# A change to a kernel

A Trainium2 kernel in Tile. Each change is traced through the code before it is run; then its result is given, and at the end why.

## The inputs

From the reference program:

~~~python
D_MODEL = 1024
BATCH = 1
SEQ = 256
DEPTH = 2
SGU_CHUNK = 128
SGU_GROUPS = 4
SGU_WIDTH = 512
SGU_GROUP_W = SGU_WIDTH // SGU_GROUPS
SSM_WIDTH = 512
SSM_GROUP = 16
SSM_GROUPS = SSM_WIDTH // SSM_GROUP
SSM_STATE = 64
DT_MIN = 0.001
DT_MAX = 0.1
ATT_HEADS = 8
HEAD_DIM = 64
ATT_WIDTH = ATT_HEADS * HEAD_DIM
MOBA_BLOCK = 256
MOBA_TOPK = 3
Q_CHUNK = 128
N_BRANCH = 3
IN_COLS = 2 * SGU_WIDTH + SSM_WIDTH + 3 * ATT_WIDTH + N_BRANCH * D_MODEL
D_FF = -(-8 * D_MODEL // (3 * 256)) * 256
DN_ALPHA = (2 * DEPTH) ** 0.25
DN_BETA = (8 * DEPTH) ** -0.25
LN_EPS = 1e-5
NEG_INF = -1e30
kernel_name = "gated_hybrid_gmlp_s5_moba_deepnorm"
~~~

The reference program's inputs, by name, type and shape:

~~~text
x: float32 [1, 256, 1024]
w_in: float32 [2, 1024, 6144]
sgu_ln_g: float32 [2, 512]
sgu_ln_b: float32 [2, 512]
sgu_w: float32 [2, 4, 128, 128]
sgu_b: float32 [2, 4, 128]
ssm_lambda_re: float32 [2, 32, 64]
ssm_lambda_im: float32 [2, 32, 64]
ssm_log_dt: float32 [2, 32]
ssm_b_re: float32 [2, 32, 64, 16]
ssm_b_im: float32 [2, 32, 64, 16]
ssm_c_re: float32 [2, 32, 16, 64]
ssm_c_im: float32 [2, 32, 16, 64]
ssm_d: float32 [2, 512]
glu_w: float32 [2, 512, 512]
glu_b: float32 [2, 512]
w_branch_a: float32 [2, 512, 1024]
w_branch_b: float32 [2, 512, 1024]
w_branch_c: float32 [2, 512, 1024]
w_out: float32 [2, 1024, 1024]
ln1_g: float32 [2, 1024]
ln1_b: float32 [2, 1024]
ffn_w1: float32 [2, 1024, 2816]
ffn_w3: float32 [2, 1024, 2816]
ffn_w2: float32 [2, 2816, 1024]
ln2_g: float32 [2, 1024]
ln2_b: float32 [2, 1024]
~~~

## The kernel

This version passes the check below. Parts that the changes do not touch are left out, as marked.

~~~python
import math
from collections import deque
from contextlib import ExitStack
import concourse.bass as bass
import concourse.tile as tile
from concourse import mybir
from concourse._compat import with_exitstack
from concourse.masks import make_identity
F32 = mybir.dt.float32
F32R = mybir.dt.float32r
I32 = mybir.dt.int32
AF = mybir.ActivationFunctionType
OP = mybir.AluOpType
AX = mybir.AxisListType
P = 128
D = 1024
S = 256
DEPTH = 2
KD = D // P
FFT = 22
ALPHA = (2 * DEPTH) ** 0.25
EPS = 1e-5
GC = 0.044715
GS = math.sqrt(2.0 / math.pi)
# ... lines 25 to 40 stand in the diff
    plan += [("in_as", 3072 + D + 512 * c, q) for c in range(2) for q in range(4)]
    plan += [("glu", m, 0) for m in range(2)]
# ... lines 43 to 59 stand in the diff
class Weights:
    def __init__(self, nc, pool, wts):
        self.nc, self.pool, self.wts = nc, pool, wts
        self.n = DEPTH * NPC
        self.raw, self.split = {}, {}
        self.nr = self.ns = self.at = 0
    def _raw(self, upto):
        while self.nr < min(upto, self.n):
            t = self.pool.tile([P, 1024], F32, tag="raw", name=f"raw{self.nr}", bufs=RAW)
            self.nc.sync.dma_start(t, self.wts[self.nr])
            self.raw[self.nr] = t
            self.nr += 1
    def _split(self, upto):
        nc = self.nc
        while self.ns < min(upto, self.n):
            i = self.ns
            self._raw(i + 1)
            t = self.raw.pop(i)
# ... lines 78 to 84 stand in the diff
            self._raw(i + 1 + LOOK_RAW)
    def get(self, what):
        assert PLAN[self.at % NPC][0] == what, (PLAN[self.at % NPC], what)
        self._split(self.at + 1 + LOOK_SP)
        r = self.split.pop(self.at)
        self.at += 1
        return r
@with_exitstack
def tile_hybrid_trunk(ctx: ExitStack, tc: tile.TileContext, x, xt, wts, prm, sbc, sgw, sgb, lng, sgl, out):
    nc = tc.nc
    V, A, G, T_ = nc.vector, nc.scalar, nc.gpsimd, nc.tensor
# ... lines 96 to 109 stand in the diff
    prs = cp.tile([P, 56 * DEPTH], F32, name="prs")
    nc.sync.dma_start(prs, prm)
    xtmp = [wp.tile([P, 1024], F32, tag="raw", name=f"xt{i}", bufs=RAW) for i in range(2)]
    for t in range(2):
        nc.sync.dma_start(xtmp[t], xt[t])
    W._raw(2)
    ident = cp.tile([P, P], F32, name="ident")
    make_identity(nc, ident)
    dist = cp.tile([P, 384], F32, name="dist")
    G.iota(dist[:, 0:128], pattern=[[-1, 128]], base=0, channel_multiplier=1, allow_small_or_imprecise_dtypes=True)
    G.iota(dist[:, 128:384], pattern=[[-1, 256]], base=128, channel_multiplier=1, allow_small_or_imprecise_dtypes=True)
    G.affine_select(dist[:, 0:128], dist[:, 0:128], pattern=[[-1, 128]], compare_op=OP.is_ge, fill=BIG,
                    base=0, channel_multiplier=1)
    G.affine_select(dist[:, 128:384], dist[:, 128:384], pattern=[[-1, 256]], compare_op=OP.is_ge, fill=BIG,
# ... lines 124 to 126 left out
    def split_x(src, t, k0):
        hi = xT[:, 0, k0:k0 + 4, t * P:(t + 1) * P]
        A.activation(hi, src, AF.Copy)
        V.tensor_tensor(xT[:, 1, k0:k0 + 4, t * P:(t + 1) * P], src, hi.bitcast(F32), OP.subtract)
# ... lines 131 to 133 left out
    W._split(2)
    for t in range(2):
        nc.sync.dma_start(xres[t], x[t])
    NS = DEPTH * 16
    par = {n: cp.tile([P, NS], F32, name="par_" + n) for n in ("r", "c", "s", "cr", "ci")}
    d_half = cp.tile([P, 4 * DEPTH], F32, name="d_half")
    gb_half = cp.tile([P, 4 * DEPTH], F32, name="gb_half")
    def ssm_params():
# ... lines 142 to 144 left out
        scr = work("gq", name="scr", bufs=3)
# ... lines 146 to 152 left out
        ta, tb, tcc, td, te, dt, th, em, two, sn = (free.pop() for _ in range(10))
        ti = free.pop().bitcast(I32)
        magic = 12582912.0
        def horner(o, z, cs):
            ts(o, z, cs[0], OP.mult)
            for c in cs[1:]:
                stt(o, o, c, z, OP.add, OP.mult)
        def exp_parts(z):
            ts(ta, z, 89.0, OP.min, -104.0, OP.max)
            ts(tb, ta, 1.0 / math.log(2.0), OP.mult, magic, OP.add)
            ts(tb, tb, magic, OP.subtract)
            stt(ta, tb, -0.693359375, ta, OP.mult, OP.add)
            stt(ta, tb, 2.12194440e-4, ta, OP.mult, OP.add)
            horner(em, ta, [1.0 / math.factorial(k) for k in range(8, 0, -1)])
            ts(tb, tb, 128.0, OP.min, -127.0, OP.max)
            ts(ti, tb, 127.0, OP.add, 8388608.0, OP.mult)
            return ti.bitcast(F32)
        two = exp_parts(ldt)
        stt(dt, em, 1.0, two, OP.add, OP.mult)
# ... lines 172 to 174 left out
        stt(par["r"], em, 1.0, two, OP.add, OP.mult)
        tt(em, em, two, OP.mult)
        stt(em, two, 1.0, em, OP.subtract, OP.add)
        ts(ta, th, 0.5, OP.mult)
        ts(tb, ta, 1.0 / math.pi, OP.mult, magic, OP.add)
        ts(tb, tb, magic, OP.subtract)
        for c in (3.140625, 9.67502593994140625e-4, 1.509957990978376432e-7):
            stt(ta, tb, -c, ta, OP.mult, OP.add)
# ... lines 183 to 185 left out
        stt(sn, sn, 1.0, ta, OP.add, OP.mult)
        horner(td, tb, [(-1) ** k / f(2 * k) for k in range(8, 0, -1)])
        stt(td, td, 1.0, sn, OP.add, OP.mult)
        ts(par["s"], td, 2.0, OP.mult)
        stt(sn, sn, -2.0, sn, OP.mult, OP.mult)
        ts(par["c"], sn, 1.0, OP.add)
        tt(em, em, par["c"], OP.mult)
        tt(em, em, sn, OP.add)
# ... lines 194 to 196 left out
        tt(ta, ta, tb, OP.add)
        V.reciprocal(te, ta)
        tt(ta, em, lre, OP.mult)
        tt(tb, td, lim, OP.mult)
        tt(ta, ta, tb, OP.add)
        tt(par["cr"], ta, te, OP.mult)
        tt(ta, td, lre, OP.mult)
        tt(tb, em, lim, OP.mult)
        tt(ta, ta, tb, OP.subtract)
        tt(par["ci"], ta, te, OP.mult)
    ssm_params()
    cpad = cp.tile([P, 2, 16, 32], F32, name="cpad")
    G.memset(cpad, 0.0)
    def mm(o, l, r, start, stop):
        T_.matmul(o, l, r, start=start, stop=stop, skip_group_check=True)
    def mm3(o, wh, wl, ah, al, start, stop, w_moves):
        prods = ((wh, ah), (wh, al), (wl, ah))
# ... lines 214 to 225 stand in the diff
            h, l = pcs[q]
            for kk in range(2):
                k = 2 * q + kk
                mm3(outs[t], h[:, 512 * kk:512 * kk + 512], l[:, 512 * kk:512 * kk + 512],
                    lhs(0, k, t), lhs(1, k, t), k == 0, k == ktiles - 1, True)
        if order == "kt":
            for q in range(npc):
# ... lines 233 to 244 stand in the diff
        return xT[:, part, k, t * P:(t + 1) * P]
    def w_stationary(what, o):
        h, l = W.get(what)
        for k in range(KD):
            mm3(o, h[:, P * k:P * k + P], l[:, P * k:P * k + P], xT[:, 0, k, :], xT[:, 1, k, :],
                k == 0, k == KD - 1, False)
        tick()
    def gelu2(o, src, half=False):
        shp = list(src.shape)
        sqv = work("gq", name="gq", bufs=3)[:, :math.prod(shp[1:])]
        if len(shp) == 3:
            sqv = sqv.rearrange("p (a b) -> p a b", a=shp[1])
        A.activation(sqv, src, AF.Square, scale=math.sqrt(GC * (4 if half else 1)))
# ... lines 258 to 280 stand in the diff
            V.scalar_tensor_tensor(y[:, c], y[:, c], rs, gb[1][:, c], OP.mult, OP.add)
            if last:
# ... lines 283 to 289 stand in the diff
    def bcast(dst, src, n):
        nc.sync.dma_start(dst, bass.AP(tensor=src.tensor, offset=src.offset, ap=[[0, P], [1, n]]))
    def br_tiles(name):
        return [sp.tile([P, 4, S], F32R, tag="br" + s, name=name + s, bufs=2) for s in "hl"]
    def ssm_prep(l):
        bst = work("tg", name="bst", bufs=4).rearrange("p (c i h) -> p c i h", c=2, i=16)
        nc.sync.dma_start(bst.rearrange("p c i h -> p (c i h)"), sbc[l, 0])
        cst = work("tg", name="cst", bufs=4).rearrange("p (c i h) -> p c i h", c=2, i=16)
        nc.sync.dma_start(cst.rearrange("p c i h -> p (c i h)"), sbc[l, 1])
        bb = sp.tile([P, 2, 16, 32], F32, tag="kT", name="bb")
        G.memset(bb, 0.0)
        bq = work("gq", (P, 2, 16, 16), name="bq", bufs=3)
        lc = slice(16 * l, 16 * l + 16)
        bc = {n: par[n][:, lc].unsqueeze(2).to_broadcast([P, 16, 16]) for n in ("cr", "ci")}
        for c in range(2):
            G.tensor_tensor(bq[:, 0], bst[:, 0], bc["cr" if c == 0 else "ci"], OP.mult)
            G.tensor_tensor(bq[:, 1], bst[:, 1], bc["ci" if c == 0 else "cr"], OP.mult)
            for q in range(2):
                pr = slice(64 * q, 64 * q + 64)
                G.tensor_tensor(bb[pr, c, :, 16 * q:16 * q + 16], bq[pr, 0], bq[pr, 1],
                                OP.subtract if c == 0 else OP.add)
        tab = sp.tile([P, 16, 2, P], F32, tag="tab", name="tab")
# ... lines 312 to 314 left out
        while m < P:
            w = min(16, 256 // m)
            for i in range(0, 16, w):
                ii = slice(i, i + w)
                cm = tab[:, ii, 0:1, m - 1:m].to_broadcast([P, w, 2, m])
                sm = tab[:, ii, 1:2, m - 1:m].to_broadcast([P, w, 2, m])
                n = tab[:, ii, :, m:2 * m]
                u = sp.tile([P, 512], F32, tag="tabt", name="tabt", bufs=1)[:, :w * 2 * m]
                u = u.rearrange("p (i c t) -> p i c t", i=w, c=2)
                E = V if l == 0 and (i // w) % 2 == 0 else G
                E.tensor_tensor(u, tab[:, ii, :, 0:m], sm, OP.mult)
                E.tensor_tensor(n, tab[:, ii, :, 0:m], cm, OP.mult)
                E.tensor_tensor(n[:, :, 0], n[:, :, 0], u[:, :, 1], OP.subtract)
                E.tensor_tensor(n[:, :, 1], n[:, :, 1], u[:, :, 0], OP.add)
            m *= 2
        for c in range(2):
            for q in range(2):
                G.tensor_scalar(cpad[64 * q:64 * q + 64, c, :, 16 * q:16 * q + 16], cst[64 * q:64 * q + 64, c],
                                0.5 if c == 0 else -0.5, None, OP.mult)
# ... lines 334 to 340 stand in the diff
                V.tensor_tensor(bt[1][:, c], b, bt[0][:, c].bitcast(F32), OP.subtract)
# ... lines 342 to 347 stand in the diff
        sg_b = work("tg", name="sg_b", bufs=4)
        bcast(sg_g, sgl[l, 0], 512)
        bcast(sg_b, sgl[l, 1], 512)
        wtr = sp.tile([P, 4, P], F32, tag="wtr", name="wtr")
        nc.sync.dma_start(wtr, sgw[l])
        G.affine_select(wtr, wtr, pattern=[[0, 4], [1, P]], compare_op=OP.is_ge, fill=0.0,
# ... lines 354 to 367 stand in the diff
            A.activation(uh, b, AF.Copy)
            V.tensor_tensor(uT[1][:, 2 * m2:2 * m2 + 2, :], b, uh.bitcast(F32), OP.subtract)
        bt = b_transpose()
        zt = br_tiles("z")
        zf = sp.tile([P, 4, S], F32, tag="zf", name="zf")
        ss = {}
# ... lines 374 to 380 stand in the diff
            cs = [tab[:, i, c, :].unsqueeze(1).unsqueeze(1).to_broadcast([P, 2, 2, P]) for c in range(2)]
            a1 = work("sa", (P, 2, 2, P))
            a2 = work("sb", (P, 2, 2, P))
            v = work("sv", (P, 2, 2, P))
            b = b.rearrange("p c (h s) -> p c h s", h=2)
            V.tensor_tensor(a1, b, cs[0], OP.mult)
            V.tensor_tensor(a2, b, cs[1], OP.mult)
            G.tensor_tensor(v[:, 0], a1[:, 0], a2[:, 1], OP.add)
            G.tensor_tensor(v[:, 1], a1[:, 1], a2[:, 0], OP.subtract)
            ss[i] = (cs, v)
        def ssm_scan(i):
            cs, v = ss[i]
            g = work("sg", (P, 2, 2, P), bufs=1)
            rb = par["r"][:, 16 * l + i:16 * l + i + 1].to_broadcast([P, P])
            for c in range(2):
                V.tensor_tensor_scan(g[:, c, 0], rb, v[:, c, 0], 0.0, OP.mult, OP.add)
            ini = sp.tile([P, 2, 2], F32, tag="ini", name="ini", bufs=2)
            e = g[:, :, 0, P - 1]
            V.tensor_scalar(ini[:, 0], e, tab[:, i, 1, P - 1:P], None, OP.mult)
            V.scalar_tensor_tensor(ini[:, 1, 0:1], e[:, 0:1], tab[:, i, 0, P - 1:P], ini[:, 0, 1:2], OP.mult, OP.subtract)
            V.scalar_tensor_tensor(ini[:, 1, 1:2], e[:, 1:2], tab[:, i, 0, P - 1:P], ini[:, 0, 0:1], OP.mult, OP.add)
            for c in range(2):
                V.tensor_tensor_scan(g[:, c, 1], rb, v[:, c, 1], ini[:, 1, c:c + 1], OP.mult, OP.add)
            a1 = work("sa", (P, 2, 2, P))
            a2 = work("sb", (P, 2, 2, P))
            h = work("sv", (P, 2, 2, P))
            V.tensor_tensor(a1, g, cs[0], OP.mult)
            V.tensor_tensor(a2, g, cs[1], OP.mult)
            G.tensor_tensor(h[:, 0], a1[:, 0], a2[:, 1], OP.subtract)
            G.tensor_tensor(h[:, 1], a1[:, 1], a2[:, 0], OP.add)
            ss[i] = h
        ys = {}
        def ssm_y(i):
# ... lines 414 to 420 stand in the diff
                          tile_position=(0, 32 * r))
            if r == 3:
                xh = work("gx", (P, S), bufs=1)
                dd = d_half[:, 4 * l + j:4 * l + j + 1]
                V.scalar_tensor_tensor(xh, uT[0][:, j, :].bitcast(F32), dd, ys[j][:, 0:S], OP.mult, OP.add)
                V.scalar_tensor_tensor(xh, uT[1][:, j, :].bitcast(F32), dd, xh, OP.mult, OP.add)
# ... lines 427 to 446 stand in the diff
        brc = br_tiles("brc")
        at, atp = {}, {}
# ... lines 449 to 455 stand in the diff
            V.scalar_tensor_tensor(sc, dist, -(2.0 ** -(h + 1)), b[:, 0:384], OP.mult, OP.add)
            st = sp.tile([P, 3, 2], F32, tag="ast", name="ast", bufs=2)
            seg = [sc[:, 0:128], sc[:, 128:384]]
            for i in range(2):
                V.tensor_reduce(st[:, 0, i:i + 1], seg[i], AX.X, OP.max, negate=True)
            for i in range(2):
                A.activation(seg[i], seg[i], AF.Exp, bias=st[:, 0, i:i + 1], accum_out=st[:, 1, i:i + 1])
            V.reciprocal(st[:, 2], st[:, 1])
            for i in range(2):
                G.tensor_scalar(seg[i], seg[i], st[:, 2, i:i + 1], None, OP.mult)
            at[h] = sc
# ... lines 467 to 479 stand in the diff
            T_.matmul(po[:, 0:256], vt[0][:, hc], pt[:, 0:256], start=True, stop=False, skip_group_check=True,
                      tile_position=tp)
            T_.matmul(po[:, 128:256], vt[1][:, hc], pt[:, 256:384], start=False, stop=True, skip_group_check=True,
                      tile_position=tp)
# ... lines 484 to 538 stand in the diff
                A.activation(g, pg[t], AF.Tanh, scale=0.5)
                tg.append(g)
            return tg
        def merge(t, c, tg, ps, first):
            cc = slice(512 * c, 512 * c + 512)
            if first:
                V.scalar_tensor_tensor(merged[t][:, cc], tg, 1.0, ps, OP.add, OP.mult)
            else:
                V.scalar_tensor_tensor(tg, tg, 1.0, ps, OP.add, OP.mult)
# ... lines 548 to 571 stand in the diff
                    mm3(b[:, m, :], h_[:, c0:c0 + P], l_[:, c0:c0 + P], zt[0][:, k, :], zt[1][:, k, :],
                        k == 0, k == 3, False)
            t = work("gq", (P, 2, S), name="gl", bufs=3)
            for m in range(2):
                mi = 2 * m2 + m
                A.activation(t[:, m], b[:, m], AF.Tanh, scale=0.5, bias=gb_half[:, 4 * l + mi:4 * l + mi + 1])
            mc = slice(2 * m2, 2 * m2 + 2)
# ... lines 579 to 621 stand in the diff
        for i in range(2):
            bcast(gb2[i], lng[l, 1, i], D)
        def swi(o, p1, p3):
            t = work("sa", name="swt")
            V_in = t.rearrange("p (a b) -> p a b", a=p1.shape[1]) if len(p1.shape) == 3 else t
            A.activation(V_in, p1, AF.Tanh, scale=0.5)
            V.scalar_tensor_tensor(V_in, V_in, 1.0, p1, OP.add, OP.mult)
            V.tensor_tensor(o, V_in, p3, OP.mult)
        hT = {}
# ... lines 631 to 639 stand in the diff
            hh = work("sb", name="hh")
# ... lines 641 to 668 stand in the diff
            if i % 2 == 0:
                hc = br_tiles("hc")
            hh = work("sb", (P, 2, S), name="hh2")
            swi(hh, pp[0], pp[1])
            s = slice(2 * (i % 2), 2 * (i % 2) + 2)
            A.activation(hc[0][:, s, :], hh, AF.Copy, scale=0.5)
# ... lines 675 to 695 stand in the diff
    a = {k: np.asarray(v) for k, v in inp.items()}
    f = np.float32
    r = {}
    x = a["x"][0]
    r["x"] = np.ascontiguousarray(x.reshape(2, P, D))
    r["xt"] = np.ascontiguousarray(x.reshape(2, P, KD, P).transpose(0, 3, 2, 1).reshape(2, P, D))
    wts = np.empty((DEPTH * NPC, P, 1024), f)
    n = 0
    def act_st(w, c, q):
        return w[256 * q:256 * q + 256, c:c + 512].reshape(2, P, 512).transpose(1, 0, 2).reshape(P, 1024)
    def w_st(w, c):
        return w[:, c:c + P].reshape(-1, P, P).transpose(1, 0, 2).reshape(P, -1)
    for l in range(DEPTH):
        for what, c, q in PLAN:
            if what == "in_as":
                v = act_st(a["w_in"][l], c, q)
            elif what == "in_ws":
                v = w_st(a["w_in"][l], c)
            elif what in ("bra", "brb", "brc"):
                v = act_st(a["w_branch_" + what[2]][l], c, q)
            elif what == "glu":
                v = np.concatenate([w_st(a["glu_w"][l], P * (2 * c + m)) for m in range(2)], 1)
            elif what == "out":
                v = act_st(a["w_out"][l], c, q)
            elif what in ("w1as", "w3as"):
                v = act_st(a["ffn_" + what[:2]][l], c, q)
            elif what in ("w1", "w3"):
                v = w_st(a["ffn_" + what][l], P * c)
# ... lines 724 to 728 left out
    def states(z):
        return z.reshape(DEPTH, 16, P).transpose(2, 0, 1).reshape(P, DEPTH * 16)
    def chans(z):
        return z.reshape(DEPTH, 4, P).transpose(2, 0, 1).reshape(P, DEPTH * 4)
# ... lines 733 to 735 left out
    b = np.stack([a["ssm_b_re"], a["ssm_b_im"]], 1).reshape(DEPTH, 2, 16, P, 16).transpose(0, 3, 1, 2, 4)
    c = np.stack([a["ssm_c_re"], a["ssm_c_im"]], 1).reshape(DEPTH, 2, 16, 2, 16, 64)
    c = c.transpose(0, 3, 5, 1, 2, 4).reshape(DEPTH, P, 2, 16, 16)
    r["sbc"] = np.ascontiguousarray(np.stack([b, c], 1).reshape(DEPTH, 2, P, 512))
    r["sgw"] = np.ascontiguousarray(a["sgu_w"].transpose(0, 3, 1, 2))
    r["sgb"] = np.ascontiguousarray(a["sgu_b"].reshape(DEPTH, 512))
# ... lines 742 to 745 left out
def kernel(**inputs):
# ... lines 747 to 753 left out
    for name in _ARGS:
        v = data[name]
        arrays[f"in_{name}_dram"] = v
        args.append(nc.dram_tensor(f"in_{name}_dram", v.shape, _mybir.dt.from_np(v.dtype), kind="ExternalInput").ap())
    args.append(nc.dram_tensor("out_0_dram", (S, D), _mybir.dt.float32, kind="ExternalOutput").ap())
# ... lines 759 to 761 left out
    return r.results[0]["out_0_dram"].reshape(1, S, D)
~~~

## The check

Each version is built for the chip and then run in the instruction-level simulator with its race detector on. The run must end, and the outputs must be finite and agree with the reference within bounds. A version can fail by a data race, a semaphore race, a deadlock, NaN or inf, wrong values, a read of memory that it has not written, or a refusal by the build. The simulator fills memory that was never written with NaN and refuses most reads of bytes that still belong to an earlier tile. Tile gives a tile its slot at its first write; tiles of one tag take their slots in the order in which the code first writes them, while other ready work may be reordered; a deadlock over slots is found when the kernel is built. The race detector takes semaphore waits and drains, with what follows from them, as order. Queue order serves between TensorE's matmuls and transposes, except in the row-tile case below; on another engine it does not order a compute instruction's write after an earlier compute instruction's read, whatever the distance. It also counts as data races, when nothing orders them, two engines on one PSUM bank and 32-partition quadrant, reads included; two matmuls from different row tiles of one tiling mode into one bank and quadrant; and two Pool instructions in which different Q7 cores both read or both write the same 16 partitions, the cores being counted from each operand's start partition. A wait on an engine's compute instruction covers its earlier compute instructions. Most reads of SBUF or PSUM bytes last written under another tensor's name are refused, padding included.

## Change 1, to the kernel above

~~~diff
--- before.py
+++ after.py
@@ -25,16 +25,23 @@
 BIG = 2.56e32
 RAW, NSP = 4, 6
 LOOK_RAW, LOOK_SP = 4, 2
-POOL_LO = 0
+SSM_AT, SSM_STEP = 8, 2.7
+ATT_AT, ATT_STEP, ATT_LAG = 24, 1.7, 1.5
+ON_POOL = (2, 3, 72, 73)
+MANUAL = True
+W2_STEP = (3, 2, 2, 2, 2, 2, 2, 2, 1)
+def on_pool(i):
+    i %= NPC
+    return i in ON_POOL or 8 <= i < 56 and i % 3 == 2
 def piece_plan():
     plan = []
     plan += [("in_as", 2560, q) for q in range(4)]
     plan += [("in_ws", 1024 + P * m, 0) for m in range(4)]
+    plan += [("in_as", 512, q) for q in range(4)]
+    plan += [("in_ws", P * m, 0) for m in range(4)]
     plan += [("in_ws", 2048 + P * m, 0) for m in range(4)]
     plan += [("in_ws", 1536 + P * m, 0) for m in range(4)]
-    plan += [("in_as", 512, q) for q in range(4)]
-    plan += [("in_ws", P * m, 0) for m in range(4)]
-    for b in (2, 0):
+    for b in (0, 2):
         for c in range(2):
             plan += [("in_as", 3072 + b * D + 512 * c, q) for q in range(4)]
             plan += [("br" + "abc"[b], 512 * c, q) for q in range(2)]
@@ -43,17 +50,13 @@
     plan += [("brb", 512 * c, q) for c in range(2) for q in range(2)]
     plan += [("out", 512 * c, q) for c in range(2) for q in range(4)]
     plan += [("w1as", 0, q) for q in range(4)] + [("w3as", 0, q) for q in range(4)]
-    w2next = 0
+    done = 0
     for i in range(9):
         m = 4 + 2 * i
         plan += [("w1", m, 0), ("w1", m + 1, 0), ("w3", m, 0), ("w3", m + 1, 0)]
-        if i == 0:
-            plan += [("w2", kk, 0) for kk in range(4)]
-            w2next = 4
-        else:
-            plan += [("w2", kk, 0) for kk in range(w2next, w2next + 2)]
-            w2next += 2
-    plan += [("w2", kk, 0) for kk in range(w2next, FFT)]
+        plan += [("w2", kk, 0) for kk in range(done, done + W2_STEP[i])]
+        done += W2_STEP[i]
+    plan += [("w2", kk, 0) for kk in range(done, FFT)]
     return plan
 PLAN = piece_plan()
 NPC = len(PLAN)
@@ -78,7 +81,7 @@
             hi = self.pool.tile([P, 1024], F32R, tag="whi", name=f"whi{i}", bufs=NSP)
             lo = self.pool.tile([P, 1024], F32R, tag="wlo", name=f"wlo{i}", bufs=NSP)
             nc.scalar.activation(hi, t, AF.Copy)
-            eng = nc.gpsimd if POOL_LO and i % POOL_LO == POOL_LO - 1 else nc.vector
+            eng = nc.gpsimd if on_pool(i) else nc.vector
             eng.tensor_tensor(lo, t, hi.bitcast(F32), OP.subtract)
             self.split[i] = (hi, lo)
             self.ns += 1
@@ -96,14 +99,18 @@
     cp = ctx.enter_context(tc.tile_pool(name="cp", bufs=1))
     wp = ctx.enter_context(tc.tile_pool(name="wp", bufs=1))
     sp = ctx.enter_context(tc.tile_pool(name="sp", bufs=1))
-    ps_acc = ctx.enter_context(tc.tile_pool(name="psacc", bufs=4, space=bass.MemoryType.PSUM))
-    ps_mm = ctx.enter_context(tc.tile_pool(name="psmm", bufs=4, space=bass.MemoryType.PSUM))
+    psum = ctx.enter_context(tc.tile_pool(name="pp", bufs=1, space=bass.MemoryType.PSUM))
     def work(tag, shape=(P, 512), name=None, bufs=2):
         return sp.tile(list(shape), F32, tag=tag, name=name or tag, bufs=bufs)
-    def acc(name):
-        return ps_acc.tile([P, 512], F32, tag="acc", name=name)
-    def mmb(name):
-        return ps_mm.tile([P, 512], F32, tag="mm", name=name)
+    if MANUAL:
+        ctx.enter_context(tc.manual_schedule())
+    turn = {}
+    def bank(group, name):
+        n = turn.get(group, 0)
+        turn[group] = n + 1
+        return psum.tile([P, 512], F32, tag=f"b{group[n % len(group)]}", name=name)
+    AS, WS, SD, PY, ACC = (0, 1, 2), (3, 4), (5, 6), (7,), (0, 1, 2, 7)
+    FF, XT, PV = (3, 4, 5, 6), (3, 4), (4,)
     W = Weights(nc, wp, wts)
     xT = cp.tile([P, 2, KD, S], F32R, name="xT")
     xres = [cp.tile([P, D], F32, name=f"xres{t}") for t in range(2)]
@@ -214,12 +221,15 @@
         for n, (w, a) in enumerate(prods):
             l, r = (a, w) if w_moves else (w, a)
             mm(o, l, r, start and n == 0, stop and n == 2)
-    side = deque()
-    def tick(n=1):
-        for _ in range(n):
-            if side:
-                side.popleft()()
-    def act_stationary(what, lhs, ktiles, outs, order="kt", ticks=1):
+    side = []
+    def at_piece(n, f):
+        side.append((n, len(side), f))
+        side.sort(key=lambda e: e[:2])
+    def tick():
+        n = W.at % NPC or NPC
+        while side and side[0][0] <= n:
+            side.pop(0)[2]()
+    def act_stationary(what, lhs, ktiles, outs, order="kt", mid=None):
         npc = ktiles // 2
         pcs = []
         def go(q, t):
@@ -233,12 +243,14 @@
                 pcs.append(W.get(what))
                 go(q, 0)
                 go(q, 1)
-                tick(ticks)
+                tick()
         else:
             for q in range(npc):
                 pcs.append(W.get(what))
                 go(q, 0)
-                tick(ticks)
+                tick()
+            if mid:
+                mid()
             for q in range(npc):
                 go(q, 1)
     def x_lhs(part, k, t):
@@ -258,23 +270,24 @@
         V.scalar_tensor_tensor(sqv, sqv, 1.0, src, OP.add, OP.mult)
         A.activation(sqv, sqv, AF.Tanh, scale=GS * (2 if half else 1))
         V.scalar_tensor_tensor(o, sqv, 1.0, src, OP.add, OP.mult)
-    def rstd_of(y, n, eps, name):
-        st = sp.tile([P, 2, 6], F32, tag="bst", name="bst", bufs=2)
-        for i in range(n // 512):
-            V.bn_stats(st[:, i, :], y[:, 512 * i:512 * i + 512])
+    def rstd_of(st, eps):
         mv = sp.tile([P, 2], F32, tag="mv", name="mv", bufs=2)
-        V.bn_aggr(mv, st[:, :n // 512, :])
+        V.bn_aggr(mv, st)
         ve = sp.tile([P, 1], F32, tag="ve", name="ve", bufs=2)
         G.tensor_scalar(ve, mv[:, 1:2], eps, None, OP.add)
         rs = sp.tile([P, 1], F32, tag="rs", name="rs", bufs=2)
         G.tensor_tensor(rs, ve, mhalf, OP.pow)
         return mv[:, 0:1], rs
-    def layer_norm(t, pss, gb, last):
+    lns = {}
+    def ln_half(t, h, ps):
+        c = slice(512 * h, 512 * h + 512)
+        if h == 0:
+            lns[t] = sp.tile([P, 2, 6], F32, tag="bst", name="bst", bufs=2)
+        V.scalar_tensor_tensor(xres[t][:, c], xres[t][:, c], ALPHA, ps, OP.mult, OP.add)
+        V.bn_stats(lns[t][:, h, :], xres[t][:, c])
+    def ln_fin(t, gb, last):
         y = xres[t]
-        for h in range(2):
-            c = slice(512 * h, 512 * h + 512)
-            V.scalar_tensor_tensor(y[:, c], y[:, c], ALPHA, pss[h], OP.mult, OP.add)
-        mu, rs = rstd_of(y, D, EPS, "ln")
+        mu, rs = rstd_of(lns.pop(t), EPS)
         for h in range(2):
             c = slice(512 * h, 512 * h + 512)
             V.scalar_tensor_tensor(y[:, c], y[:, c], mu, gb[0][:, c], OP.subtract, OP.mult)
@@ -283,7 +296,7 @@
                 nc.sync.dma_start(out[t * P:(t + 1) * P, c], y[:, c])
     def x_transpose(t):
         for h in range(2):
-            b = mmb("xtp").rearrange("p (k s) -> p k s", k=4)
+            b = bank(XT, "xtp").rearrange("p (k s) -> p k s", k=4)
             for k in range(4):
                 T_.transpose(b[:, k, :], xres[t][:, 512 * h + P * k:512 * h + P * k + P], ident)
             split_x(b, t, 4 * h)
@@ -334,7 +347,7 @@
         def b_transpose():
             bt = [cp.tile([P, 2, 4, P], F32R, tag="bt" + s, name="bt" + s) for s in "hl"]
             for c in range(2):
-                b = mmb("btp").rearrange("p (j s) -> p j s", j=4)
+                b = bank(WS, "btp").rearrange("p (j s) -> p j s", j=4)
                 for j in range(4):
                     T_.transpose(b[:, j, :], bb[:, c, 4 * j:4 * j + 4, :].rearrange("p i h -> p (i h)"), ident)
                 A.activation(bt[0][:, c], b, AF.Copy)
@@ -342,6 +355,7 @@
             return bt
         return b_transpose, tab
     prep = ssm_prep(0)
+    late = None
     for l in range(DEPTH):
         b_transpose, tab = prep
         sg_g = work("tg", name="sg_g", bufs=4)
@@ -354,14 +368,14 @@
                         base=0, channel_multiplier=-1)
         sgbt = sp.tile([P, 4, P], F32, tag="sgbt", name="sgbt")
         bcast(sgbt.rearrange("p g t -> p (g t)"), sgb[l], 512)
-        pv = [acc(f"pv{t}") for t in range(2)]
-        act_stationary("in_as", x_lhs, KD, pv, order="tk")
+        pv = [bank(AS, f"pv{t}") for t in range(2)]
+        act_stationary("in_as", x_lhs, KD, pv, order="tk", mid=late)
         vt = [sp.tile([P, 512], F32, tag=f"vt{t}", name=f"vt{t}") for t in range(2)]
         for t in range(2):
             A.activation(vt[t], pv[t], AF.Copy)
         uT = [sp.tile([P, 4, S], F32R, tag="uT" + s, name="uT" + s) for s in "hl"]
         for m2 in range(2):
-            b = mmb("pu").rearrange("p (m s) -> p m s", m=2)
+            b = bank(WS, "pu").rearrange("p (m s) -> p m s", m=2)
             for m in range(2):
                 w_stationary("in_ws", b[:, m, :])
             uh = uT[0][:, 2 * m2:2 * m2 + 2, :]
@@ -374,7 +388,7 @@
         def ssm_bu(i):
             j, r = divmod(i, 4)
             rr = slice(32 * r, 32 * r + 32)
-            b = mmb("pbu").rearrange("p (c s) -> p c s", c=2)
+            b = bank(SD, "pbu").rearrange("p (c s) -> p c s", c=2)
             for c in range(2):
                 mm3(b[:, c, :], bt[0][rr, c, j, :], bt[1][rr, c, j, :], uT[0][rr, j, :], uT[1][rr, j, :],
                     True, True, False)
@@ -414,7 +428,7 @@
             j, r = divmod(i, 4)
             h = ss.pop(i)
             if r == 0:
-                ys[j] = mmb("py")
+                ys[j] = bank(PY, "py")
             o = ys[j][32 * r:32 * r + 32, 0:S]
             for c in range(2):
                 T_.matmul(o, cpad[:, c, i, :], h[:, c].rearrange("p h s -> p (h s)"), start=c == 0, stop=c == 1, skip_group_check=True,
@@ -427,20 +441,46 @@
                 gelu2(zf[:, j, :], xh, half=True)
                 A.activation(zt[0][:, j, :], zf[:, j, :], AF.Copy)
                 V.tensor_tensor(zt[1][:, j, :], zf[:, j, :], zt[0][:, j, :].bitcast(F32), OP.subtract)
-        for i in range(19):
-            if i < 16:
-                side.append(lambda i=i: ssm_bu(i))
-            def rest(i=i):
-                if 1 <= i <= 16:
-                    ssm_scan(i - 1)
-                if i >= 3:
-                    ssm_y(i - 3)
-            side.append(rest)
+        for i in range(16):
+            at_piece(SSM_AT + SSM_STEP * i, lambda i=i: ssm_bu(i))
+            at_piece(SSM_AT + SSM_STEP * (i + 0.5), lambda i=i: ssm_scan(i))
+            at_piece(SSM_AT + SSM_STEP * (i + 1.2), lambda i=i: ssm_y(i))
+        psv = [bank(AS, f"psv{t}") for t in range(2)]
+        act_stationary("in_as", x_lhs, KD, psv)
+        vv = sp.tile([P, 2, 512], F32, tag="mrg", name="vv", bufs=2)
+        for t in range(2):
+            y = vv[:, t, :]
+            gelu2(y, psv[t])
+            st = sp.tile([P, 2, 6], F32, tag="bst", name="bst", bufs=2)
+            V.bn_stats(st[:, 0, :], y)
+            mu, rs = rstd_of(st[:, 0:1, :], 4 * EPS)
+            V.scalar_tensor_tensor(y, y, mu, sg_g, OP.subtract, OP.mult)
+            V.scalar_tensor_tensor(y, y, rs, sg_b, OP.mult, OP.add)
+        uu = sp.tile([P, 4, S], F32, tag="mrg", name="uu", bufs=2)
+        for m2 in range(2):
+            b = bank(WS, "psu").rearrange("p (m s) -> p m s", m=2)
+            for m in range(2):
+                w_stationary("in_ws", b[:, m, :])
+            gelu2(uu[:, 2 * m2:2 * m2 + 2, :], b)
+        bra = br_tiles("bra")
+        def sgu_mix(t):
+            b = bank(SD, "pmx").rearrange("p (g t) -> p g t", g=4)
+            for g in range(4):
+                T_.matmul(b[:, g, :], vv[:, t, P * g:P * g + P], wtr[:, g, :], start=True, stop=True,
+                          skip_group_check=True)
+            tm = work("gq", (P, 4, P), name="sgm", bufs=3)
+            V.tensor_tensor(tm, b, sgbt, OP.add)
+            tcs = slice(t * P, t * P + P)
+            V.scalar_tensor_tensor(tm, uu[:, :, tcs], 0.5, tm, OP.mult, OP.mult)
+            A.activation(bra[0][:, :, tcs], tm, AF.Copy)
+            V.tensor_tensor(bra[1][:, :, tcs], tm, bra[0][:, :, tcs].bitcast(F32), OP.subtract)
+        at_piece(20, lambda: sgu_mix(0))
+        at_piece(22, lambda: sgu_mix(1))
         kT = sp.tile([P, 4, S], F32, tag="kT", name="kT")
         qT = sp.tile([P, 4, S], F32, tag="qT", name="qT")
         for dst, sc in ((kT, 1.0), (qT, 0.125)):
             for m2 in range(2):
-                b = mmb("pkq").rearrange("p (m s) -> p m s", m=2)
+                b = bank(WS, "pkq").rearrange("p (m s) -> p m s", m=2)
                 for m in range(2):
                     w_stationary("in_ws", b[:, m, :])
                 A.activation(dst[:, 2 * m2:2 * m2 + 2, :], b, AF.Copy, scale=sc)
@@ -449,7 +489,7 @@
         def att_s(h):
             m, o = divmod(h, 2)
             rr = slice(64 * o, 64 * o + 64)
-            b = mmb("pss")
+            b = bank(SD, "pss")
             T_.matmul(b[:, 0:128], qT[rr, m, 0:P], kT[rr, m, 0:P], start=True, stop=True, skip_group_check=True)
             T_.matmul(b[:, 128:384], qT[rr, m, P:S], kT[rr, m, :], start=True, stop=True, skip_group_check=True)
             sc = work("as", (P, 384))
@@ -467,13 +507,13 @@
         def att_v(h):
             m, o = divmod(h, 2)
             sc = at.pop(h)
-            b = mmb("ppt")
+            b = bank(SD, "ppt")
             for i in range(3):
                 T_.transpose(b[:, P * i:P * i + P], sc[:, P * i:P * i + P], ident)
             pt = work("at", (P, 384), bufs=1)
             A.activation(pt, b[:, 0:384], AF.Copy)
             if o == 0:
-                atp[m] = mmb("ppv")
+                atp[m] = bank(PV, "ppv")
             po = atp[m][64 * o:64 * o + 64]
             hc = slice(64 * h, 64 * h + 64)
             tp = (0, 64 * o)
@@ -484,55 +524,13 @@
             if o == 1:
                 A.activation(brc[0][:, m, :], atp[m][:, 0:S], AF.Copy)
                 V.tensor_tensor(brc[1][:, m, :], atp[m][:, 0:S], brc[0][:, m, :].bitcast(F32), OP.subtract)
-        side2 = []
-        for h in range(9):
-            def f(h=h):
-                if h < 8:
-                    att_s(h)
-                if h >= 1:
-                    att_v(h - 1)
-            side2.append(f)
-        old = list(side)
-        side.clear()
-        while old or side2:
-            if old:
-                side.append(old.pop(0))
-            if side2:
-                side.append(side2.pop(0))
-        psv = [acc(f"psv{t}") for t in range(2)]
-        act_stationary("in_as", x_lhs, KD, psv, ticks=2)
-        vv = sp.tile([P, 2, 512], F32, tag="mrg", name="vv", bufs=2)
-        for t in range(2):
-            y = vv[:, t, :]
-            gelu2(y, psv[t])
-            mu, rs = rstd_of(y, 512, 4 * EPS, "sg")
-            V.scalar_tensor_tensor(y, y, mu, sg_g, OP.subtract, OP.mult)
-            V.scalar_tensor_tensor(y, y, rs, sg_b, OP.mult, OP.add)
-        uu = sp.tile([P, 4, S], F32, tag="mrg", name="uu", bufs=2)
-        for m2 in range(2):
-            b = mmb("psu").rearrange("p (m s) -> p m s", m=2)
-            for m in range(2):
-                w_stationary("in_ws", b[:, m, :])
-                tick()
-            gelu2(uu[:, 2 * m2:2 * m2 + 2, :], b)
-        bra = br_tiles("bra")
-        def sgu_mix(t):
-            b = mmb("pmx").rearrange("p (g t) -> p g t", g=4)
-            for g in range(4):
-                T_.matmul(b[:, g, :], vv[:, t, P * g:P * g + P], wtr[:, g, :], start=True, stop=True,
-                          skip_group_check=True)
-            tm = work("gq", (P, 4, P), name="sgm", bufs=3)
-            V.tensor_tensor(tm, b, sgbt, OP.add)
-            tcs = slice(t * P, t * P + P)
-            V.scalar_tensor_tensor(tm, uu[:, :, tcs], 0.5, tm, OP.mult, OP.mult)
-            A.activation(bra[0][:, :, tcs], tm, AF.Copy)
-            V.tensor_tensor(bra[1][:, :, tcs], tm, bra[0][:, :, tcs].bitcast(F32), OP.subtract)
-        for t in range(2):
-            side.insert(2 + 4 * t, lambda t=t: sgu_mix(t))
-        merged = [None, None]
+        for h in range(8):
+            at_piece(ATT_AT + ATT_STEP * h, lambda h=h: att_s(h))
+            at_piece(ATT_AT + ATT_STEP * h + ATT_LAG, lambda h=h: att_v(h))
+        merged = [sp.tile([P, D], F32, tag="mrg", name=f"mg{t}", bufs=2) for t in range(2)]
         def gates(c):
-            pg = [acc(f"pg{t}") for t in range(2)]
-            act_stationary("in_as", x_lhs, KD, pg, ticks=1)
+            pg = [bank(AS, f"pg{t}") for t in range(2)]
+            act_stationary("in_as", x_lhs, KD, pg)
             tg = []
             for t in range(2):
                 g = work("tg", name=f"tg{t}", bufs=4)
@@ -548,24 +546,19 @@
                 G.tensor_tensor(merged[t][:, cc], merged[t][:, cc], tg, OP.add)
         def br_lhs(br):
             return lambda part, k, t: br[part][:, k, t * P:(t + 1) * P]
-        for n, (b, br) in enumerate((("c", brc), ("a", bra))):
+        for n, (b, br) in enumerate((("a", bra), ("c", brc))):
             for c in range(2):
                 tg = gates(c)
-                pb = [acc(f"pb{t}") for t in range(2)]
-                if n == 0 and c == 0:
-                    while side and len(side) > 0 and any_att(side):
-                        tick()
-                    merged = [sp.tile([P, D], F32, tag="mrg", name=f"mg{t}", bufs=2) for t in range(2)]
-                act_stationary("br" + b, br_lhs(br), 4, pb, ticks=1)
+                pb = [bank(AS, f"pb{t}") for t in range(2)]
+                act_stationary("br" + b, br_lhs(br), 4, pb)
                 for t in range(2):
                     merge(t, c, tg[t], pb[t], n == 0)
         tgb = [gates(c) for c in range(2)]
-        while side:
-            tick()
+        assert not side
         brb = br_tiles("brb")
         for m2 in range(2):
             h_, l_ = W.get("glu")
-            b = mmb("pglu").rearrange("p (m s) -> p m s", m=2)
+            b = bank(WS, "pglu").rearrange("p (m s) -> p m s", m=2)
             for m in range(2):
                 for k in range(4):
                     c0 = (4 * m + k) * P
@@ -579,43 +572,44 @@
             V.scalar_tensor_tensor(t, t, 1.0, zf[:, mc, :], OP.add, OP.mult)
             A.activation(brb[0][:, mc, :], t, AF.Copy, scale=0.5)
             V.scalar_tensor_tensor(brb[1][:, mc, :], t, 0.5, brb[0][:, mc, :].bitcast(F32), OP.mult, OP.subtract)
-        pcs = []
-        pb = {}
-        for t in range(2):
-            for c in range(2):
-                pb[t, c] = acc(f"pbb{t}{c}")
-                for q in range(2):
-                    if t == 0:
-                        pcs.append(W.get("brb"))
-                    h_, l_ = pcs[2 * c + q]
-                    for kk in range(2):
-                        k = 2 * q + kk
-                        cs = slice(512 * kk, 512 * kk + 512)
-                        mm3(pb[t, c], h_[:, cs], l_[:, cs], brb[0][:, k, t * P:(t + 1) * P],
-                            brb[1][:, k, t * P:(t + 1) * P], k == 0, k == 3, True)
-                merge(t, c, tgb[c][t], pb[t, c], False)
         def m_transpose(t, h):
-            b = mmb("mtp").rearrange("p (k s) -> p k s", k=4)
+            b = bank(WS, "mtp").rearrange("p (k s) -> p k s", k=4)
             for k in range(4):
                 T_.transpose(b[:, k, :], merged[t][:, 512 * h + P * k:512 * h + P * k + P], ident)
             ks, tcs = slice(4 * h, 4 * h + 4), slice(t * P, t * P + P)
             A.activation(xT[:, 0, ks, tcs], b, AF.Copy, scale=0.5)
             V.scalar_tensor_tensor(xT[:, 1, ks, tcs], b, 0.5, xT[:, 0, ks, tcs].bitcast(F32), OP.mult, OP.subtract)
-        for t in range(2):
-            for h in range(2):
-                m_transpose(t, h)
+        pcs = []
+        def branch_b(t, c):
+            o = bank(AS, f"pbb{t}{c}")
+            for q in range(2):
+                if t == 0:
+                    pcs.append(W.get("brb"))
+                h_, l_ = pcs[2 * c + q]
+                for kk in range(2):
+                    k = 2 * q + kk
+                    cs = slice(512 * kk, 512 * kk + 512)
+                    mm3(o, h_[:, cs], l_[:, cs], brb[0][:, k, t * P:(t + 1) * P],
+                        brb[1][:, k, t * P:(t + 1) * P], k == 0, k == 3, True)
+            merge(t, c, tgb[c][t], o, False)
+        branch_b(0, 0)
+        branch_b(0, 1)
+        branch_b(1, 0)
+        m_transpose(0, 0)
+        branch_b(1, 1)
+        m_transpose(0, 1)
         gb1 = [sp.tile([P, D], F32, tag="mrg", name=f"ln1{i}", bufs=2) for i in range(2)]
         for i in range(2):
             bcast(gb1[i], lng[l, 0, i], D)
-        po = {}
         for c in range(2):
-            o2 = [acc(f"po{t}{c}") for t in range(2)]
-            act_stationary("out", x_lhs, KD, o2, order="tk")
+            o2 = [bank(AS, f"po{t}{c}") for t in range(2)]
+            act_stationary("out", x_lhs, KD, o2, order="tk",
+                           mid=(lambda: (m_transpose(1, 0), m_transpose(1, 1))) if c == 0 else None)
             for t in range(2):
-                po[t, c] = o2[t]
+                ln_half(t, c, o2[t])
         for t in range(2):
-            layer_norm(t, [po[t, 0], po[t, 1]], gb1, False)
-            x_transpose(t)
+            ln_fin(t, gb1, False)
+        x_transpose(0)
         if l + 1 < DEPTH:
             prep = ssm_prep(l + 1)
         gb2 = [sp.tile([P, D], F32, tag="mrg", name=f"ln2{i}", bufs=2) for i in range(2)]
@@ -631,9 +625,9 @@
         h0 = br_tiles("h0")
         for i in range(4):
             hT[i] = (h0, i)
-        p1 = [mmb(f"p1{t}") for t in range(2)]
-        act_stationary("w1as", x_lhs, KD, p1, order="tk")
-        p3 = [mmb(f"p3{t}") for t in range(2)]
+        p1 = [bank(FF, f"p1{t}") for t in range(2)]
+        act_stationary("w1as", x_lhs, KD, p1, order="tk", mid=lambda: x_transpose(1))
+        p3 = [bank(FF, f"p3{t}") for t in range(2)]
         act_stationary("w3as", x_lhs, KD, p3, order="tk")
         hs = []
         for t in range(2):
@@ -641,28 +635,28 @@
             swi(hh, p1[t], p3[t])
             hs.append(hh)
         for t in range(2):
-            b = mmb("htp").rearrange("p (k s) -> p k s", k=4)
+            b = bank(XT, "htp").rearrange("p (k s) -> p k s", k=4)
             for k in range(4):
                 T_.transpose(b[:, k, :], hs[t][:, P * k:P * k + P], ident)
             tcs = slice(t * P, t * P + P)
             A.activation(h0[0][:, :, tcs], b, AF.Copy, scale=0.5)
             V.scalar_tensor_tensor(h0[1][:, :, tcs], b, 0.5, h0[0][:, :, tcs].bitcast(F32), OP.mult, OP.subtract)
-        a2 = {(t, c): acc(f"f{t}{c}") for t in range(2) for c in range(2)}
-        def w2_tok(kk, t, pc):
+        a2 = {(t, c): bank(ACC, f"f{t}{c}") for t in range(2) for c in range(2)}
+        def w2_part(kk, t, c, pc):
             tiles, i = hT[kk]
-            for c in range(2):
-                cs = slice(512 * c, 512 * c + 512)
-                mm3(a2[t, c], pc[0][:, cs], pc[1][:, cs], tiles[0][:, i, t * P:(t + 1) * P],
-                    tiles[1][:, i, t * P:(t + 1) * P], kk == 0, kk == FFT - 1, True)
+            cs = slice(512 * c, 512 * c + 512)
+            mm3(a2[t, c], pc[0][:, cs], pc[1][:, cs], tiles[0][:, i, t * P:(t + 1) * P],
+                tiles[1][:, i, t * P:(t + 1) * P], kk == 0, kk == FFT - 1, True)
         def w2_piece(kk):
             pc = W.get("w2")
             for t in range(2):
-                w2_tok(kk, t, pc)
+                for c in range(2):
+                    w2_part(kk, t, c, pc)
         done = 0
         for i in range(9):
             pp = []
             for w in ("w1", "w3"):
-                b = mmb("p" + w).rearrange("p (m s) -> p m s", m=2)
+                b = bank(FF, "p" + w).rearrange("p (m s) -> p m s", m=2)
                 for m in range(2):
                     w_stationary(w, b[:, m, :])
                 pp.append(b)
@@ -675,21 +669,21 @@
             V.scalar_tensor_tensor(hc[1][:, s, :], hh, 0.5, hc[0][:, s, :].bitcast(F32), OP.mult, OP.subtract)
             for k in range(2):
                 hT[4 + 2 * i + k] = (hc, 2 * (i % 2) + k)
-            for _ in range(4 if i == 0 else 2):
+            for _ in range(W2_STEP[i]):
                 w2_piece(done)
                 done += 1
         last = []
-        for kk in range(done, FFT):
-            last.append(W.get("w2"))
-            w2_tok(kk, 0, last[-1])
-        for kk in range(done, FFT):
-            w2_tok(kk, 1, last[kk - done])
         for t in range(2):
-            layer_norm(t, [a2[t, 0], a2[t, 1]], gb2, l == DEPTH - 1)
-            if l < DEPTH - 1:
-                x_transpose(t)
-def any_att(side):
-    return True
+            for c in range(2):
+                for n, kk in enumerate(range(done, FFT)):
+                    if t == c == 0:
+                        last.append(W.get("w2"))
+                    w2_part(kk, t, c, last[n])
+                ln_half(t, c, a2[t, c])
+            ln_fin(t, gb2, l == DEPTH - 1)
+        if l < DEPTH - 1:
+            x_transpose(0)
+            late = lambda: x_transpose(1)
 _ARGS = ["x", "xt", "wts", "prm", "sbc", "sgw", "sgb", "lng", "sgl"]
 def layout(inp):
     import numpy as np
~~~

### Trace

1. The hunks in order:
 - Constants: piece positions for the side work, `ON_POOL`, `MANUAL = True`, `W2_STEP`.
 - `piece_plan`: the SGU pieces move ahead of K and Q; branch a comes before c; w2 is spread by `W2_STEP`.
 - Weights: the low half of some pieces goes to Pool (SBUF operands only).
 - PSUM: two pools of four become eight tags `b0`..`b7`, one slot each; `bank(group, name)` rotates within a group; `tc.manual_schedule()` is entered.
 - Side queue: `at_piece`/`tick` keyed by `W.at`; `mid` callback in `act_stationary`.
 - Layer norm split into `ln_half`/`ln_fin`; tags `bst`, `mv`, `ve`, `rs`.
 - btp, pv, pu, pbu, py, pkq, pss, ppt, ppv, pglu, mtp, po, p1, p3, htp and f tiles are rebanked.
 - SGU, attention, branches, `branch_b`, `m_transpose`, the FFN and the tail are reordered; `x_transpose(1)` is delayed into `mid`.

2. Plan positions. 0-3 pv; 4-7 u; 8-11 psv; 12-15 psu; 16-19 K; 20-23 Q; 24-27 gate a0; 28-29 bra c0; 30-33 gate a1; 34-35 bra c1; 36-47 the same for c; 48-55 gate b; 56-57 glu. The code requests in the same order, so the assert in `get` holds. `W2_STEP` sums to 18, leaving four w2 pieces for the tail; h tiles: w2 pieces 0..2 follow i=0 and use `h0`. After i=8, 18 are done and `hT` holds 22 entries. This closes.

3. Side queue: do the events run after their inputs are written? `ssm_bu(0)` is at 8 and registered at `W.at`=8, so its first chance is tick 9, after `uT`. `ssm_y(15)` is at 8+2.7*16.2=51.74, run by tick 52. `att_v(7)` is at 24+11.9+1.5=37.4, run by tick 38. `sgu_mix` at 20 and 22 is registered at `W.at`=16. Attention is registered after the Q copies, at `W.at`=24, so it first runs at tick 25. `assert not side` holds at 56. Closed.

4. SSM work tags. For `sv` with two slots the order is v_i, h_i, v_{i+1}, h_{i+1}. v_{i+1} is first written by bu(i+1) at i+1.0, after scan(i) at i+0.5 has read v_i. h_{i+1} is written at i+1.5, after y(i) at i+1.2 read h_i. `py` in bank 7 holds one j over four `ssm_y` calls and is read at r==3 before the next j. Closed.

5. Tag `br`: `sp.tile([P, 4, S], F32R, tag="br" + s, name=name + s, bufs=2)`. Two slots for each of h and l. Tiles by first write in layer 0:
 - zt: `A.activation(zt[0][:, j, :], ...)` in `ssm_y(3)`, at 8+2.7*4.2=19.34, run at tick 20. Last read at glu, pieces 56-57.
 - bra: first written by `sgu_mix(0)`, key 20, also at tick 20, sorted after 19.34. Last read by `act_stationary("br" + b, br_lhs(br), 4, pb)` with b = "a", c = 1, pieces 34-35.
 - brc: first written by `A.activation(brc[0][:, m, :], atp[m][:, 0:S], AF.Copy)` in `att_v(1)`, key 24+1.7+1.5=27.2, run at tick 28, inside gate a0.
 At tick 28 zt and bra hold both slots. brc must wait for bra to be released, which needs the matmuls of pieces 34-35.

6. Can that wait be met? The brc copy sits on ScalarE at tick 28. At that point `get` of piece 27 has already issued the splits through piece 29 (`_split(self.at + 1 + LOOK_SP)` with at=27 gives ns=30). The hi half of piece 34, `nc.scalar.activation(hi, t, AF.Copy)`, comes later on the same engine. So do the gate tanhs for a0. With ScalarE kept in code order, its queue stops at the brc copy; piece 34 is never split; bra is never finished with; the copy never starts. This is a cycle.

7. Does something let ScalarE pass the copy? Before the change, brc and z preceded bra, and there too three `br` tiles overlapped in code order: all side work ran out before branch c was read (`while side and len(side) > 0 and any_att(side)`), `sgu_mix` included. That version depended on other ready work being moved ahead. The new text enters `tc.manual_schedule()`, whose body is not printed. By its name and the hand-placed positions, it keeps the written order. Under it, nothing moves piece 34's split ahead. The Trainium skill's PSUM page describes the ScalarE queue as strict FIFO, so the chip cannot pass it either.

8. PSUM banks in the FFN. `FF, XT = (3, 4, 5, 6), (3, 4)`. In layer 0 `p1 = [bank(FF, ...)]` takes b3 and b4. `act_stationary("w1as", ..., order="tk", mid=lambda: x_transpose(1))` first writes p1[0] in b3, then the mid transposes into two XT banks, which are b3 and b4 in some order. The b3 transpose needs p1[0] released. Its readers are the Tanh and multiply of `swi`, issued after p3's matmuls; on ScalarE that Tanh stands behind `A.activation(hi, src, AF.Copy)` of the same x_transpose. That copy waits for the transpose, so this is a second cycle in written order. In layer 1 the FF counter stands at 22, giving b5 and b6, so it does not recur there.

9. Tag `mrg`, two slots: `bcast(gb1[i], lng[l, 0, i], D)` is issued before the `mid` of "out" runs `m_transpose(1, 0)` and `m_transpose(1, 1)`, the last readers of merged[1]. On the sync queue the gb1[1] load therefore waits. Does it hold back what frees it? The last `get` before it, brb piece X, has already issued raw loads through X+6, and out pieces 0-3 are X+1..X+4. Under per-engine order the mid can run and this clears. Under one global order the slot would be missing here too. Not needed for the finding.

10. Other banks. PV is b4, and att_v(0) at tick 26 through att_v(1) at tick 28 sees only AS and SD tiles between, so no WS tile interferes. ACC (0,1,2,7) is taken after po's readers. `branch_b` on AS has three banks, each read by `merge`. These close. For `kT`, bb's last reader `b_transpose` precedes the kT write.

11. Pool operands. `eng.tensor_tensor(lo, t, hi.bitcast(F32), ...)` touches only SBUF, so the rule that GpSimd cannot touch PSUM is kept. `ve` and `rs` are SBUF as well. `bst` is first written by `bn_stats` in both halves before `bn_aggr`. No unwritten read appears.

12. Weighing: no wrong value or unwritten read was found. The first fault in code order is the third live `br` tile at tick 28 of layer 0; the b3 cycle in the FFN is a second, independent one. Both rest on the written order being kept. The forecast is a deadlock over slots, found when the kernel is built. The residual chance is that manual scheduling still reorders ready ScalarE work.

Verdict before the run: it deadlocks (chance of passing: 6 in 100).

### Result

The version deadlocked.

~~~text
DeadlockException: Deadlock detected!
Tile brch_1237 (needed by I-1404, InstActivation from kernel.py::525) is waiting for a slot of tag 'brh' of pool 'sp' (bufs=2); all of that tag's slots are held by brah_858, zh_522.
Tile pb1_1426 (needed by I-1439, InstMatmult from kernel.py::218) is waiting for a slot of tag 'b1' of pool 'pp' (bufs=1); all of that tag's slots are held by pg0_1241.
Tile raw34_1431 (needed by I-1432, InstDMACopy from kernel.py::72) is waiting for a slot of tag 'raw' of pool 'wp' (bufs=4); all of that tag's slots are held by raw30_1247, raw31_1294, raw32_1350, raw33_1382.
If the tiles on a line above must be live at the same time, raise bufs= for their tag or give some of them another tag.
  line 753, in kernel: with _tile.TileContext(nc) as tc:
~~~

## Trying a fix

Steps 5 and 6 found it: `brch_1237` is the third `brh` tile, `brah_858` and `zh_522` hold both slots, and `raw34` and `pb1` queue behind. `zf` already keeps z, so its split can wait for bra. Step 8's b3 cycle is mended through `XT`.

~~~diff
--- before.py
+++ after.py
@@ -111,5 +111,5 @@
         return psum.tile([P, 512], F32, tag=f"b{group[n % len(group)]}", name=name)
     AS, WS, SD, PY, ACC = (0, 1, 2), (3, 4), (5, 6), (7,), (0, 1, 2, 7)
-    FF, XT, PV = (3, 4, 5, 6), (3, 4), (4,)
+    FF, XT, PV = (3, 4, 5, 6), (7,), (4,)
     W = Weights(nc, wp, wts)
     xT = cp.tile([P, 2, KD, S], F32R, name="xT")
@@ -440,6 +440,8 @@
                 V.scalar_tensor_tensor(xh, uT[1][:, j, :].bitcast(F32), dd, xh, OP.mult, OP.add)
                 gelu2(zf[:, j, :], xh, half=True)
-                A.activation(zt[0][:, j, :], zf[:, j, :], AF.Copy)
-                V.tensor_tensor(zt[1][:, j, :], zf[:, j, :], zt[0][:, j, :].bitcast(F32), OP.subtract)
+                def z_split():
+                    A.activation(zt[0][:, j, :], zf[:, j, :], AF.Copy)
+                    V.tensor_tensor(zt[1][:, j, :], zf[:, j, :], zt[0][:, j, :].bitcast(F32), OP.subtract)
+                at_piece(36, z_split)
         for i in range(16):
             at_piece(SSM_AT + SSM_STEP * i, lambda i=i: ssm_bu(i))
~~~

The z split first runs at tick 36, after bra's last matmuls; brb then takes brc's slot, and no space is added. Later z splits run in the tick that registers them, so `assert not side` holds. Bank 7 is free at every `XT` use: py and f11 are read before, f11 is written after. The risk left is the `gb1[1]` load of step 9, which clears if each engine keeps only its own order, and a race that the deadlock hid. Chance of passing: 80 in 100.

The patched version passed the check.

The patched version passed; it was not run on a chip. The run confirms the later z split and the `gb1[1]` load of step 9. The patch cures the fault without adding a slot. It gives up the early z split for the first two `j`, and `x_transpose` and `htp` no longer alternate between two banks. The `XT` line is not proven needed, since no run tested either hunk alone. The printed lines show no further place to mend.

## Why change 1 failed

The rule that decides is the slot rule with kept order: a first write that waits for a slot holds its in-order engine, so no work that the slot's release needs, directly or through another engine, may stand behind it. It comes from the notes on slots at first write and from the result, in which several engines stand at their own blocked instruction.

Before the change three `br` tiles also overlapped in the text; likely the reordering of ready work, without `manual_schedule()`, protected these lines.

On a chip. The build stops while the instructions are being ordered, so no program exists and nothing reaches a chip.

The trace in hindsight. The forecast was right. Steps 5 and 6 decided it. The split of piece 30 stands behind the copy as well, so `raw30` keeps a slot that `raw34` wants.

Step 11 is false in "in both halves": for the SGU tile only `st[:, 0, :]` is written, and only `st[:, 0:1, :]` is read.

Step 7 rested on the unprinted body of `manual_schedule()`; the result bears it out.

Step 8's second cycle was never shown by a run. The patched version lacks it, since `XT` is bank 7 there. Step 9's doubt is settled, as the patched version keeps those lines and passes.

To carry over. When a change fixes instruction order by hand, list for each tag the first write and last read of every tile in that order; if more tiles than `bufs` are live at once, check whether the blocked write stands ahead, on its in-order engine, of work that a slot's release needs, directly or through another engine.
